# A change to a kernel

A Trainium2 kernel in raw Bass. Each change is traced through the code before it is run; then its result is given, and at the end why.

## The inputs

From the reference program:

~~~python
D_MODEL = 2048
BATCH = 1
SEQ = 256
DEPTH = 1
GDN_HEADS = 8
GDN_HEAD_DIM = 128
GDN_WIDTH = GDN_HEADS * GDN_HEAD_DIM
GDN_CONV = 4
GDN_CHUNK = 64
MOBA_HEADS = 8
MOBA_HEAD_DIM = 128
MOBA_WIDTH = MOBA_HEADS * MOBA_HEAD_DIM
MOBA_BLOCK = 256
MOBA_TOPK = 3
MOBA_QBLOCK = 64
ROPE_THETA = 500000.0
ROPE_DIM = MOBA_HEAD_DIM // 4
D_FF = 5632
FFN_CONV = 3
NORM_EPS = 1e-6
NEG_INF = -1e30
IN_SPLITS = (3 * GDN_WIDTH, GDN_HEADS, GDN_HEADS, GDN_WIDTH, 3 * MOBA_WIDTH, D_MODEL, D_MODEL)
IN_DIM = sum(IN_SPLITS)
DEPTH_2 = 2
D_MIX = D_MODEL
HEAD_DIM = 128
N_HEADS_A = 8
N_HEADS_B = 8
D_A = N_HEADS_A * HEAD_DIM
D_B = N_HEADS_B * HEAD_DIM
IDX_HEADS = 16
IDX_DIM = 64
TOPK_MAX = 256
Q_BLOCK = 128
RET_CHUNK = 128
N_BUCKETS = 32
MAX_EXACT = 16
MAX_DISTANCE = 128
ROPE_BASE = 10000.0
EPS = 1e-6
IN_SIZES = (D_A, HEAD_DIM, HEAD_DIM, D_A, IDX_HEADS * IDX_DIM, IDX_DIM, IDX_HEADS, D_B, D_B, D_B, D_B)
_drawn_inputs = setup_inputs
def setup_inputs(seed=0):
    out = dict(first_inputs(seed))
    for name, value in second_inputs(seed + 1).items():
        if name != "x":
            out[name + "_2"] = value
    return out
def setup_inputs(seed=0):
    import zlib
    import numpy as np
    out = dict(_drawn_inputs(seed))
    spreads = {}
    factors = {'ln1': 4.019,
     'gdn_norm': 7.1,
     'ln2': 3.595,
     'ffn_conv_bias': 6.709,
     'b_mod_2': 2.699,
     'q_norm_gain_2': 8.0,
     'k_norm_gain_2': 8.0,
     'ret_norm_gain_2': 5.429,
     'rel_bias_2': 4.74}
    for name, (base, spread) in spreads.items():
        noise = np.random.default_rng([zlib.crc32(name.encode()), seed]).standard_normal(out[name].shape)
        drawn = base * np.exp(spread * noise) if base else spread * noise
        out[name] = jnp.asarray(drawn.astype(out[name].dtype))
    for name, factor in factors.items():
        out[name] = (out[name] * factor).astype(out[name].dtype)
    return out
~~~

## The kernel

This version passes the check below. Parts that the changes do not touch are left out, as marked.

~~~python
import math
from contextlib import ExitStack
import concourse.bass as bass
from concourse import mybir
import numpy as np
F32 = mybir.dt.float32
BF16 = mybir.dt.bfloat16
F32R = mybir.dt.float32r
I32 = mybir.dt.int32
ALU = mybir.AluOpType
ACT = mybir.ActivationFunctionType
AX = mybir.AxisListType.X
ADD, SUB, MUL, MAX, MIN = ALU.add, ALU.subtract, ALU.mult, ALU.max, ALU.min
D = 2048
S = 256
# ... lines 16 to 69 left out
    h = np.arange(8, dtype=np.float32)
    lg = np.log1p(-np.exp2(-5.0 - h)).astype(np.float32)
    j = np.arange(128)
    out = np.zeros((128, 8, 256), np.float32)
    for hh in range(8):
        d0 = np.arange(256)[None, :] - j[:, None]
        out[:, hh, 0:256] = np.where(d0 >= 0, np.exp(lg[hh] * np.maximum(d0, 0)), 0.0)
    return (out * np.float32(128.0 ** -0.5)).astype(np.float32).reshape(128, 2048)
def thresholds():
    out = list(range(1, 17))
    for b in range(17, 32):
        out.append(int(math.ceil(16.0 * 8.0 ** ((b - 16) / 16.0) - 1e-9)))
    return out
class Signal:
    def __init__(self, sem, by=1):
        self.sem, self.by, self.n, self.at, self.rehearsal = sem, by, 0, {}, True
    def begin(self):
        self.n, self.rehearsal = 0, False
    def step(self, *event):
        self.n += self.by
        self.at[event] = self.n
        return self.sem, self.by
    def after(self, *event):
        return self.sem, self.at.get(event, 1) if self.rehearsal else self.at[event]
class Slot:
    def __init__(self, at, landed=None, last=10 ** 6):
        self.at, self.landed, self.last, self.users = at, landed, last, []
class Mute:
    def __getattr__(self, name):
        return lambda *a, **k: self
class Job:
    def __init__(self, kind, *at):
        self.kind, self.at, self.buf, self.hold = kind, at, {}, {}
        self.ps = self.block = self.half = None
    def now(self):
        j = Job(self.kind, *self.at)
        j.buf, j.hold, j.ps, j.block, j.half = dict(self.buf), dict(self.hold), self.ps, self.block, self.half
        return j
def mid(a, n):
    return a.unsqueeze(1).to_broadcast([a.shape[0], n, a.shape[1]])
def rep(a, n):
    return a.unsqueeze(2).to_broadcast([a.shape[0], a.shape[1], n])
def mm(e, o, l, x, start=True, stop=True):
    return e.matmul(o, l, x, start=start, stop=stop, skip_group_check=True)
def build(nc, t, out):
    ctx = ExitStack()
    with ctx:
        program(nc, t, out, ctx)
PAUSES = {
    "xpose": (6, 1, 1), "setup": (2, 1, 1, 1, 1), "rope": (0, 2, 1), "moba": (1, 1, 1, 4, 2, 1, 1),
    "bd": (4, 2, 8, 3, 1), "ki": (4, 2, 1), "convq": (0, 1, 1, 4, 2, 1), "convk": (0, 1, 1, 4, 2, 1), "rest": (6,), "convv": (0, 1, 1),
    "z": (0, 1), "gdn": (2, 1, 1, 1, 2) + 14 * (2,) + (1, 1, 1, 1, 1, 4, 1, 1), "merge": (0, 0, 1, 1),
    "upg": (0, 1), "upv": (0, 1, 1), "biasin": (3, 1, 1, 1, 1, 1), "bias": (2,) + 12 * (2, 4, 1), "rope2": (12, 2, 2, 1), "modend": (3,),
    "indexer": 7 * (1,) + (5,) + 5 * (1,), "kn": (0, 3, 2, 1), "qn": (0, 1, 2, 1),
    "sparse": (1, 1, 1, 4, 3, 1), "rot": (0, 1), "retain": (4, 2, 2, 3, 4, 1, 1), "glu": (0, 1, 1),
}
PLACES = {
    ('bias',): (2, 2, 4, 1, 2, 4, 6, 0, 4, 1, 2, 4, 1, 2, 4, 1, 2, 4, 1, 2, 4, 1, 2, 4, 1, 2, 4, 1, 2, 4, 1, 2, 4, 1, 2, 4, 1),
    ('convq', 'q', 1): (0, 3, 1, 4, 2, 1),
    ('gdn', 0): (3, 1, 1, 1, 2, 2, 2, 2, 2, 2, 2, 2, 2, 2, 2, 2, 2, 2, 2, 1, 1, 1, 1, 1, 4, 1, 1),
    ('modend', 0, 2): (1,), ('modend', 1, 0): (3,), ('modend', 1, 5): (4,), ('retain', 0, 2): (5, 1, 2, 3, 4, 1, 1),
    ('retain', 0, 3): (4, 2, 2, 3, 5, 0, 1), ('retain', 1, 0): (4, 1, 3, 3, 4, 1, 1),
    ('retain', 1, 3): (4, 5, 2, 3, 4, 1, 1), ('setup',): (2, 2, 0, 1, 1), ('sparse', 0, 1): (4, 1, 1, 4, 3, 1),
    ('sparse', 0, 3): (5, 1, 1, 4, 3, 1), ('xpose', 2, 0): (8, 1, 1), ('xpose', 2, 1): (3, 4, 1),
    ('xpose', 2, 3): (10, 1, 1),
}
MODS = {94: 3, 107: 4, 124: 3, 154: -2, 160: -1, 166: 2}
def pauses(job):
    return PLACES.get((job.kind, *job.at), PAUSES.get(job.kind, ()))
USES = {
    "sumsq": ["+s -s@sumsq.sq"],
    "vt": ["+b -b@vt_act.copy"],
    "setup": ["", "+a -a@setup_act.vt1 +b -b@setup_act.vt2", "+a -a@setup_act.vt3 +b -b@setup_act.vt4",
              "+a -a@setup_act.vt5"],
    "xpose": ["", "+a -a@xpose_act.c0", "+b -b@xpose_act.c1"],
    "xpose0": ["", "+a -a@xpose_dve.c0", "+b -b@xpose_dve.c1"],
    "rope": ["+s", "", "+b +z -b@rope_dve.sin -s@rope_dve.cos&rope_pe.swap -z@rope_dve.sum"],
    "moba": ["+a +b -a@moba_dve.m0 -b@moba_dve.m1", "", "", "", "+c +d -c@moba_act.pt0 -d@moba_act.pt1",
             "+f -f@moba_act.out +s", "-s@moba_dve.lo"],
    "bd": ["+s", "+b", "-b@bd_act.copy1 -s@bd_pe.tr", "+b -b@bd_dve.gcn"],
    "ki": ["+s", "+b", "-b@wi_act.copy1 -s@ki_pe.tr"],
    "convq": ["", "", "+z", "", "+b", "-b@conv_act.root", "-z@conv_dve.inv"],
    "convv": ["", "", "+z", "-z@conv_dve.silu"],
    "z": ["+s", "-s@z_dve.silu"],
    "gdn": ["", "+a -a@gdn_dve.gl", "", "+a +b -a@gdn_dve.at3 -b@gdn_dve.qk3",
            "+a +b -a@gdn_act.vb3 -b@gdn_act.kx3", "+a -a@gdn_act.xx",
            *[s for l in range(1, 7) for s in (f"+a -a@gdn_act.pp{l}",
                                               f"+a -a@gdn_dve.{'xx' if l < 6 else 'xt'}{l}")],
            "+a +b -a@gdn_act.vn -b@gdn_act.wt", "+a -a@gdn_act.ss", "+a +b -a@gdn_act.qs1 -b@gdn_dve.v1",
            "+b -b@gdn_dve.o1", "", "", "", "+a +s -a@gdn_dve.e", "", "-s@gdn_dve.lo"],
    "merge": ["+s", "", "", "", "-s@merge_dve.lo"],
    "upg": ["+z", "", "-z@up_act.silu"],
    "upv": ["+z", "", "", "-z@up_dve.lo"],
    "bias": ["", *[s for i in range(12) for s in ("", "", f"+b -b@bias_act.e{i}")]],
    "indexer": ["+a +b -a@idx_dve.a0 -b@idx_dve.b0",
                *[f"+a +b +s +z -s@idx_dve.b{i} -z@idx_dve.b{i} -a@idx_act.a{i} -b@idx_act.b{i}"
                  for i in range(1, 8)]],
    "kn": ["+s", "+z", "+b", "-b@kn_act.root", "-s@kn_dve.ka -z@kn_dve.ka"],
    "qn": ["+s", "", "+b", "-b@qn_act.root", "-s@qn_dve.inv"],
    "sparse": ["+a +b -a@sp_dve.l01 -b@sp_dve.l11", "", "", "", "+c +d -c@sp_act.pt0 -d@sp_act.pt1",
               "+f -f@sp_act.out"],
    "rot": ["+z", "-z@rot_dve.sum"],
    "retain": ["+s +z +a +b -a@ret_dve.s0 -b@ret_dve.s1", "+c -c@ret_act.out", "", "", "",
               "+f", "-f@ret_act.y1 -s@ret_pe.tr -z@ret_dve.y"],
    "glu": ["+z", "", "", "-z@glu_dve.lo"],
    "oevac": ["+s -s@o_dve.x"],
    "modend": ["", "+b -b@modend_dve.out +c -c@modend_dve.out"],
}
USES["convk"] = USES["convq"]
def program(nc, t, out, ctx):
    def sb(name, shape, dt=F32):
        return ctx.enter_context(nc.sbuf_tensor(name, shape, dt))
    SG_ = {}
    def signal(name, by=1):
        SG_[name] = Signal(ctx.enter_context(nc.semaphore(name)), by)
        return SG_[name]
    def twice(name, shape):
        c = nc.sbuf_tensor(name, shape, F32)
        plain = c.__enter__()
        c.__exit__(None, None, None)
        return plain, sb(name + "_r", shape, F32R)
    bank = [ctx.enter_context(nc.psum_tensor(f"ps{i}", [128, 512], F32)) for i in range(8)]
    hh, hhi = twice("hh", [128, KT, S])
    hlo = sb("hlo", [128, KT, S], F32R)
    cst = sb("cst", [128, NCONST])
# ... lines 195 to 200 left out
    lev = sb("lev", [128, 7, 128], BF16)
# ... lines 202 to 206 left out
    AR, ARR = twice("AR", [128, 20480])
# ... lines 208 to 318 left out
    gdn_pe, gdn_act, gdn_dve, gdn_pool = (signal(f"gdn_{n}") for n in ("pe", "act", "dve", "pool"))
# ... lines 320 to 383 left out
        for seg in range(len(pauses(job)) + 1):
            phase(job, seg)
    def enqueue(q, jobs, seg=0):
# ... lines 387 to 404 left out
    def split_chunk(j):
        kind, b, k, m = chunks[j]
        if kind == "mod":
# ... lines 408 to 413 left out
            if k + m == KT:
                enqueue(short, [Job("modend", b["layer"], b["blk"])])
# ... lines 416 to 472 left out
    def xpose_later(blk):
        enqueue(short, [Job("xpose", norm_now[0], blk)])
# ... lines 475 to 481 left out
        for seg in range(10):
# ... lines 483 to 486 left out
    def evacuate(b):
# ... lines 488 to 503 left out
        for hf, job in enumerate(jobs):
# ... lines 505 to 515 left out
            elif kind != "ga" and len(pauses(job)) > 0:
# ... lines 517 to 560 left out
    def first_norm():
# ... lines 562 to 564 left out
        tiles = [Job("xpose0" if j < 2 else "xpose", 0, j) for j in range(4)]
# ... lines 566 to 578 left out
        for seg in range(1, 10):
# ... lines 580 to 587 left out
        enqueue(short, [Job("setup")])
# ... lines 589 to 605 left out
    def lend_gk0():
        lend_ar("GK0", 2048, "raw", b_up[5], (gdn_pe, ("kt", 0)), (gdn_pe, ("kt", 1)))
    def lend_gk1():
        lend_ar("GK1", 3072, "raw", b_up[7], (gdn_pe, ("kt", 2)), (gdn_pe, ("kt", 3)))
# ... lines 610 to 619 left out
    for blk in range(2):
        b_z1 = add(W1, 3088 + 512 * blk, 512, KT, "TM", "h0", "z", (blk,),
                   None if blk else [lambda: [enqueue(queue, [Job("rest"), Job("gdn", bt)]) for bt in range(2)]])
    qkv(1)
    b_gb = [add(W1, 9232 + 512 * blk, 512, KT, "CM", "h0", "gb", (blk,),
                [launch(Job("gdn", 2), Job("gdn", 3))] if blk == 1 else None) for blk in range(4)]
# ... lines 626 to 640 left out
    def start_bias():
        enqueue(queue, [Job("bias")])
# ... lines 643 to 655 left out
    def layer2(L):
# ... lines 657 to 691 left out
        add(WIN, 1024, 256, KT, "CM", h, "kn", (L,), [launch(Job("indexer", L))])
        add(WIN, 0, 512, KT, "CM", h, "qn", (L, 0))
        add(WIN, 512, 512, KT, "CM", h, "qn", (L, 1))
        for blk in range(2):
            b = add(WIN, 3408 + 512 * blk, 512, KT, "CM", h, "rot", (L, "q", blk),
                [launch(Job("retain", L, 0), Job("retain", L, 1))] if blk
                else [lend_qi, lambda: enqueue(queue, [Job("sparse", L, hp) for hp in range(4)])])
# ... lines 699 to 703 left out
        for blk in range(2):
            b = add(WIN, 1280 + 512 * blk, 512, KT, "CM", h, "glu", (L, "a", blk),
                    [lend_sparse] if blk else [launch(Job("retain", L, 2), Job("retain", L, 3))])
# ... lines 707 to 741 left out
    for i, (at, c) in enumerate(puts):
        by.setdefault(at + MODS.get(i, 0), []).append(c)
# ... lines 744 to 772 left out
    class Gdn:
        def __init__(self, bt):
            self.bt, self.h0 = bt, 2 * bt
            base, sml = lane_use(bt)
            (self.GM, self.AT, self.XT, self.XX, self.PP, self.AL, self.QK, self.VB) = (
                carve(base + 512 * i, 4, 128) for i in range(8))
            self.KX, self.VN, self.WT, self.SS, self.QS, self.O = self.GM, self.AT, self.XX, self.AL, self.PP, self.XT
# ... lines 780 to 822 left out
    def sync_program(e):
# ... lines 824 to 830 left out
        def loads(J, seg):
            e.dma_start(alog, t["gdn_a_log"].rearrange("a h -> (a h)").partition_broadcast(128)).then_inc(*in_rows.step("alog"))
            e.dma_start(dtb, t["gdn_dt_bias"].rearrange("a h -> (a h)").partition_broadcast(128)).then_inc(*in_rows.step("dtb"))
            e.dma_start(levf, t["cst"][:, C_LEV:NLOAD].rearrange("p (l n) -> p l n", l=7)).then_inc(*in_rows.step("lev"))
# ... lines 835 to 865 left out
        def bias_in(J, seg):
            pos2 = t["positions_2"].rearrange("a s -> (a s)")
            if seg == 1:
                e.wait_ge(*bias_pool.after("zero"))
                e.dma_start(PQR, pos2.partition_broadcast(128)).then_inc(*in_bias.step("pos"))
            if 1 <= seg <= 4:
                g = seg - 1
                pp = slice(32 * g, 32 * g + 32)
                e.dma_start(RBP[pp, :], t["rel_bias_2"]).then_inc(*in_bias.step("p", g))
                e.dma_start(RBM[32 * g + 1:32 * g + 32, :], t["rel_bias_2"][0:31, :]).then_inc(*in_bias.step("m", g))
            if seg >= 5:
                for g in (2 * seg - 10, 2 * seg - 9):
                    pp = slice(32 * g, 32 * g + 32)
                    for kb in range(2):
                        e.dma_start(PKC[pp, 32 * kb:32 * kb + 32],
# ... lines 881 to 897 left out
        for what, *a in steps:
            if what == "send":
                send(*a)
            elif what == "phase" and a[0].kind in parts:
                parts[a[0].kind](*a)
        e.wait_ge(*stored.after(1, 3))
    def tensor_program(e):
# ... lines 905 to 954 left out
        def setup(J, seg):
# ... lines 956 to 1033 left out
        def bd_job(J, seg):
            if seg == 1:
                hold(e, J, "b")
                e.wait_ge(*bd_act.after("copy0"))
                for i in range(2):
                    q = e.transpose(pb(J, "b")[:, 16 * i:16 * i + 16], st(J, "s")[0:16, 128 * i:128 * i + 128], ident[0:16, 0:16])
                q.then_inc(*bd_pe.step("tr"))
            if seg == 3:
                hold(e, J, "b")
                e.wait_ge(*bd_dve.after("g"))
                fp(pb(J, "b")[:, 0:16], tri, gd.rearrange("p n c -> p (n c)")).then_inc(*bd_pe.step("sum"))
        def conv(J, seg):
            if seg == 4 and J.at[0] != "v":
                hold(e, J, "b")
                e.wait_ge(*conv_act.after("sq", *J.at))
                for u in range(4):
                    q = fp(pb(J, "b")[:, u:u + 1], st(J, "z")[:, 128 * u:128 * u + 128], ones[:, 0:1])
                q.then_inc(*conv_pe.step("sum", *J.at))
        def gdn(J, seg):
            bt, = J.at
            G = Gdn(bt)
            a, b = (pb(J, n) if n in J.buf else None for n in "ab")
            if seg == 1:
                hold(e, J, "a")
                e.wait_ge(*bd_dve.after("g"))
                for u, h, n, c in G.U:
                    q = fp(quarter(a, u), gd[:, n, h:h + 1].to_broadcast([128, 128]), tri)
                q.then_inc(*gdn_pe.step("row", bt))
            if seg == 3:
                hold(e, J, "a", "b")
                e.wait_ge(*conv_dve.after("inv", "k", bt))
                e.wait_ge(*conv_dve.after("inv", "q", bt))
                for u, h, n, c in G.U:
                    q = fp(quarter(a, u), GK[:, h, c], GK[:, h, c])
                q.then_inc(*gdn_pe.step("kk", bt))
                for u, h, n, c in G.U:
                    q = fp(quarter(b, u), GK[:, h, c], GQ[:, h, c])
                q.then_inc(*gdn_pe.step("kq", bt))
            if seg == 4:
                hold(e, J, "a", "b")
                e.wait_ge(*conv_dve.after("silu", "v", bt))
                for u, h, n, c in G.U:
                    q = e.transpose(quarter(a, u), GV[:, h, c], ident)
                q.then_inc(*gdn_pe.step("vt", bt))
                for u, h, n, c in G.U:
                    q = e.transpose(quarter(b, u), GK[:, h, c], ident)
                q.then_inc(*gdn_pe.step("kt", bt))
            if seg == 5:
                hold(e, J, "a")
                e.wait_ge(*gdn_dve.after("xt0", bt))
                for u in range(4):
                    q = e.transpose(quarter(a, u), G.XT[:, u, :], ident)
                q.then_inc(*gdn_pe.step("xx", bt))
            if 6 <= seg <= 17:
                l = (seg - 4) // 2
                w = 1 << l
                hold(e, J, "a")
                if seg % 2 == 0:
                    e.wait_ge(*gdn_pool.after(f"al{l}", bt))
                    if l == 1:
                        e.wait_ge(*gdn_act.after("xx", bt))
                    else:
                        e.wait_ge(*gdn_dve.after(f"xx{l - 1}", bt))
                    for u in range(4):
                        q = fp(blocked(a[:, 64 * u:64 * u + 64], w), G.AL[:, u, :], halfway(G.XX[:, u, :], 0, w))
                    q.then_inc(*gdn_pe.step(f"pp{l}", bt))
                else:
                    e.wait_ge(*gdn_act.after(f"pp{l}", bt))
                    for u in range(4):
                        q = fp(blocked(a[:, 64 * u:64 * u + 64], w), G.PP[:, u, :], halfway(G.XT[:, u, :], 1, w))
                    if l < 6:
                        for u in range(4):
                            q = fp(blocked(a[:, 256 + 64 * u:320 + 64 * u], w), G.XT[:, u, :], halfway(G.PP[:, u, :], 0, w))
                    q.then_inc(*gdn_pe.step(f"xt{l}", bt))
            if seg == 18:
                hold(e, J, "a", "b")
                e.wait_ge(*gdn_dve.after("xt6", bt))
                e.wait_ge(*gdn_act.after("kx3", bt))
                for u in range(4):
                    q = fp(quarter(a, u), G.XT[:, u, :], G.VB[:, u, :])
                q.then_inc(*gdn_pe.step("vn", bt))
                for q_ in range(2):
                    q = fp(quarter(b, q_), G.KX[:, 2 * q_ + 1, :], G.XT[:, 2 * q_ + 1, :])
                q.then_inc(*gdn_pe.step("wt", bt))
            if seg == 19:
                hold(e, J, "a")
                e.wait_ge(*gdn_act.after("vn", bt))
                for q_ in range(2):
                    q = fp(quarter(a, q_), G.KX[:, 2 * q_, :], G.VN[:, 2 * q_, :])
                q.then_inc(*gdn_pe.step("ss", bt))
            if seg == 20:
                hold(e, J, "a", "b")
                e.wait_ge(*gdn_act.after("ss", bt))
                for q_ in range(2):
                    q = fp(quarter(b, q_), G.WT[:, q_, :], G.SS[:, q_, :])
                q.then_inc(*gdn_pe.step("v1", bt))
                for q_ in range(2):
                    q = fp(quarter(a, q_), GQ[:, G.h0 + q_, 128:256], G.SS[:, q_, :])
                q.then_inc(*gdn_pe.step("qs", bt))
            if seg == 21:
                hold(e, J, "b")
                e.wait_ge(*gdn_dve.after("v1", bt))
                for u in range(4):
                    q = fp(quarter(b, u), G.QK[:, u, :], G.VN[:, u, :])
                q.then_inc(*gdn_pe.step("o", bt))
            if seg == 25:
                hold(e, J, "a")
                e.wait_ge(*gdn_dve.after("og", bt))
                for u in range(4):
                    q = e.transpose(quarter(a, u), G.O[:, u, :], ident)
                q.then_inc(*gdn_pe.step("tr", bt))
        def bias(J, seg):
            if seg > 0 and seg % 3 == 0:
                i = seg // 3 - 1
                b = pb(J, "b")
                hold(e, J, "b")
                e.wait_ge(*bias_dve.after(f"m{i}"))
# ... lines 1151 to 1153 left out
        def indexer(J, seg):
            L, = J.at
            if seg < 8:
# ... lines 1157 to 1159 left out
                for hf, bk in ((0, pb(J, "a")), (1, pb(J, "b"))):
                    pp = slice(64 * hf, 64 * hf + 64)
                    fp(bk[:, 0:128], QI[pp, seg, 0:128], KI[pp, 0:128])
                    q = fp(bk[:, 128:384], QI[pp, seg, 128:256], KI[pp, :])
# ... lines 1164 to 1187 left out
        def sparse(J, seg):
# ... lines 1189 to 1211 left out
        def retain(J, seg):
# ... lines 1213 to 1243 left out
        def modend(J, seg):
# ... lines 1245 to 1256 left out
        parts = {"vt": vt, "setup": setup, "xpose": x_transposed, "xpose0": x_transposed, "norm": norm, "rope": rope,
                 "moba": moba, "bd": bd_job,
                 "convq": conv, "convk": conv, "gdn": gdn, "bias": bias, "indexer": indexer, "ki": ki, "kn": kn, "qn": qn,
                 "sparse": sparse, "retain": retain, "modend": modend}
        for what, *a in steps:
            if what == "gemm":
                gemm_part(*a)
            elif what == "phase" and a[0].kind in parts:
                parts[a[0].kind](*a)
    def scalar_program(e):
        def copy(o, i, scale=1.0):
            return e.activation(o, i, ACT.Copy, scale=scale)
        def fn(o, i, f, bias=None, scale=1.0, acc=None):
            kw = {} if bias is None else {"bias": bias}
# ... lines 1271 to 1302 left out
        def setup(J, seg):
# ... lines 1304 to 1311 left out
            if seg == 4:
                e.wait_ge(*in_rows.after("all"))
                copy(lev[:, :, :], levf).then_inc(*setup_act.step("lev"))
# ... lines 1315 to 1327 left out
        def rstd(J, seg):
            n, = J.at
            e.wait_ge(*rstd_dve.after("both" if n == 2 else "sum", n))
            if n == 2:
                fn(rs2[:, 0:2], rs2[:, 0:2], ACT.Sqrt, bias=epsq_c, scale=1.0 / D).then_inc(*rstd_act.step("root", n))
                fn(rst[:, 0:2], rst[:, 0:2], ACT.Sqrt, bias=eps_c, scale=1.0 / D).then_inc(*rstd_act.step("rootf", n))
            else:
                fn(rst[:, 0:2], rst[:, 0:2], ACT.Sqrt, bias=eps_c, scale=1.0 / D).then_inc(*rstd_act.step("root", n))
# ... lines 1336 to 1341 left out
        def norm(J, seg):
            n, = J.at
            if 1 <= seg <= 8:
# ... lines 1345 to 1349 left out
                else:
                    a = s_[:, 0:256]
                    first(hhi[:, k + 1, :], s_[:, 256:512])
                    fn(hhi[:, k, :], a, ACT.Identity, bias=shp[:, k:k + 1], scale=gsp[:, k:k + 1])
                    fn(a, a, ACT.Identity, bias=modcm[:, n - 2, k:k + 1], scale=gsc[:, k:k + 1]).then_inc(*norm_act.step("hi", n, k))
# ... lines 1355 to 1365 left out
        def exps(J, L0, L1, mcol, rcol, scale, need, sig):
            e.wait_ge(*need)
            for h in range(2):
                fn(L0[:, h, :], L0[:, h, :], ACT.Exp, bias=mcol[:, h:h + 1], scale=scale, acc=rcol[:, h:h + 1])
                q = fn(L1[:, h, :], L1[:, h, :], ACT.Exp, bias=mcol[:, 2 + h:3 + h], scale=scale, acc=rcol[:, 2 + h:3 + h])
# ... lines 1371 to 1395 left out
        def bd_evac(J, seg):
# ... lines 1397 to 1400 left out
            if seg == 2:
# ... lines 1402 to 1408 left out
                fn(tB, tB, ACT.Ln, bias=ones[:, 0:1]).then_inc(*bd_act.step("ln"))
# ... lines 1410 to 1413 left out
        def conv(J, seg):
# ... lines 1415 to 1432 left out
            if seg == 5 and kind != "v":
                e.wait_ge(*conv_pe.after("sum", *J.at))
                root = st(J, "z")[:, 0:4] if kind == "q" else krt[:, 4 * hp:4 * hp + 4]
                fn(root, pb(J, "b")[:, 0:4], ACT.Sqrt, bias=eps512_c if kind == "q" else eps4_c,
# ... lines 1437 to 1446 left out
        def gdn(J, seg):
# ... lines 1448 to 1450 left out
            if seg == 2:
# ... lines 1452 to 1454 left out
                for q_ in range(2):
                    q = fn(G.ekd[:, q_:q_ + 1], gcn[:, 0, G.h0 + q_:G.h0 + q_ + 1], ACT.Exp, bias=G.gl[:, q_:q_ + 1])
                q.then_inc(*gdn_act.step("ek", bt))
            if seg == 4:
                e.wait_ge(*gdn_pe.after("vt", bt))
# ... lines 1460 to 1463 left out
                e.wait_ge(*gdn_pe.after("kt", bt))
# ... lines 1465 to 1468 left out
            if seg == 5:
                e.wait_ge(*gdn_pe.after("xx", bt))
                copy(flat2(G.XX), a[:, :]).then_inc(*gdn_act.step("xx", bt))
            if 6 <= seg <= 17 and seg % 2 == 0:
                l = (seg - 4) // 2
                w = 1 << l
                e.wait_ge(*gdn_pe.after(f"pp{l}", bt))
                e.wait_ge(*gdn_pool.after(f"zero{l}", bt))
                copy(halfway(flat2(G.PP), 0, w), blocked(a[:, 0:256], w)).then_inc(*gdn_act.step(f"pp{l}", bt))
            if seg == 18:
                e.wait_ge(*gdn_pe.after("vn", bt))
                copy(flat2(G.VN), a[:, :]).then_inc(*gdn_act.step("vn", bt))
                e.wait_ge(*gdn_pe.after("wt", bt))
                copy(flat2(G.WT)[:, 0:256], b[:, 0:256]).then_inc(*gdn_act.step("wt", bt))
            if seg == 19:
                e.wait_ge(*gdn_pe.after("ss", bt))
                copy(flat2(G.SS)[:, 0:256], a[:, 0:256]).then_inc(*gdn_act.step("ss", bt))
            if seg == 20:
                e.wait_ge(*gdn_pe.after("qs", bt))
# ... lines 1488 to 1495 left out
            if seg == 23:
                e.wait_ge(*gdn_act.after("oss", bt))
                fn(G.orr, G.oss, ACT.Sqrt, bias=eps_c, scale=1.0 / 128).then_inc(*gdn_act.step("root", bt))
# ... lines 1499 to 1524 left out
        def up(J, seg):
            val, j, hf = J.at
            if seg == 0:
                hold(e, J, "z")
                block_over(J)
                for q_ in range(2):
                    ch = (FT if val else 0) + 4 * j + 2 * hf + q_
                    q = fn(st(J, "z")[:, 256 * q_:256 * q_ + 256], J.ps[hf][:, 256 * q_:256 * q_ + 256], ACT.Identity,
                           bias=col("fbias", ch), scale=col("fconv", 176 + ch))
# ... lines 1534 to 1545 left out
        def bias(J, seg):
# ... lines 1547 to 1577 left out
        def kn(J, seg):
# ... lines 1579 to 1582 left out
            if seg == 3:
# ... lines 1584 to 1586 left out
                fn(st(J, "z")[:, 0:256], pb(J, "b")[:, 0:256], ACT.Sqrt, bias=eps_c).then_inc(*kn_act.step("root", *J.at))
        def qn(J, seg):
# ... lines 1589 to 1594 left out
            if seg == 3:
                e.wait_ge(*qn_pe.after("sum", L, hp))
                fn(st(J, "s")[:, 0:4], pb(J, "b")[:, 0:4], ACT.Sqrt, bias=eps128_c, scale=128.0).then_inc(*qn_act.step("root", L, hp))
        def sparse(J, seg):
# ... lines 1599 to 1611 left out
        def indexer(J, seg):
# ... lines 1613 to 1626 left out
        def retain(J, seg):
# ... lines 1628 to 1638 left out
            if seg == 3:
                mean, var, rs = (ret_sm[hp][:, 4 * i:4 * i + 4] for i in range(3))
                e.wait_ge(*ret_act.after("var", L, hp))
                fn(rs, var, ACT.Sqrt, bias=eps_c, scale=1.0 / 128).then_inc(*ret_act.step("root", L, hp))
# ... lines 1643 to 1661 left out
        parts = {"sumsq": squares, "ahead": ahead, "vt": vt, "setup": setup, "rope2": rope2, "rstd": rstd,
                 "xpose": x_transposed, "norm": norm, "rope": rope, "mv": mv, "moba": moba, "bd": bd_evac, "convq": conv,
                 "convk": conv, "convv": conv, "z": z_evac, "gdn": gdn, "gb": gb, "merge": merge, "upg": up, "upv": up,
                 "bias": bias, "ki": ki, "qi": qi, "vb": vb, "kn": kn, "qn": qn,
                 "indexer": indexer, "sparse": sparse, "rot": rot, "retain": retain, "glu": glu}
        for what, *a in steps:
            if what in ("split", "split1"):
                split(*a)
            elif what == "phase" and a[0].kind in parts:
                parts[a[0].kind](*a)
    def vector_program(e):
        def tt(o, a, b, op):
            return e.tensor_tensor(o, a, b, op)
# ... lines 1675 to 1705 left out
        def modend(J, seg):
# ... lines 1707 to 1753 left out
        def setup(J, seg):
# ... lines 1755 to 1797 left out
        def norm(J, seg):
# ... lines 1799 to 1805 left out
            if 1 <= seg <= 8:
# ... lines 1807 to 1818 left out
                else:
                    tt(pair(s_), hh[:, k:k + 2, :], mid(bc, 2), MUL).then_inc(*norm_dve.step("over", n, k))
# ... lines 1821 to 1828 left out
        def rope(J, seg):
# ... lines 1830 to 1833 left out
            if seg == 1:
# ... lines 1835 to 1837 left out
                tt(d, pair(s_), mid(cs[:, 0, :], 2), MUL).then_inc(*rope_dve.step("cos", name, hp))
            if seg == 2:
# ... lines 1840 to 1842 left out
                tt(z, pair(pb(J, "b")[0:32, :]), mid(cs[0:32, 1, :], 2), MUL).then_inc(*rope_dve.step("sin", name, hp))
                e.wait_ge(*rope_dve.after("sin", name, hp))
                tt(d[0:32, :, :], d[0:32, :, :], z, ADD).then_inc(*rope_dve.step("sum", name, hp))
        def softmax(seg, L0, L1, mcol, rcol, sig, exp_done, scale, at, bias):
# ... lines 1847 to 1854 left out
        def moba(J, seg):
# ... lines 1856 to 1858 left out
            if seg == 0:
# ... lines 1860 to 1862 left out
                tt(L0, pair(pb(J, "a")[:, 0:256]), mid(causal0, 2), ADD).then_inc(*moba_dve.step("m0", hp))
                tt(L1, pair(pb(J, "b")[:, :]), mid(causal, 2), ADD).then_inc(*moba_dve.step("m1", hp))
# ... lines 1865 to 1872 left out
        def bd_job(J, seg):
            if seg == 2:
# ... lines 1875 to 1877 left out
                tt(tA, bd[:, :, 8:16], mid(dtb, 2), ADD).then_inc(*bd_dve.step("z"))
# ... lines 1879 to 1888 left out
                stt(gd, tA, -1.0, mid(alog, 2), MUL, MUL).then_inc(*bd_dve.step("g"))
# ... lines 1890 to 1892 left out
        def conv(J, seg):
# ... lines 1894 to 1898 left out
            if seg == 1:
                e.wait_ge(*conv_act.after("tap", *J.at))
                for i in range(3):
                    sh = 3 - i
                    for q_ in range(2):
                        x_, y_ = J.ps[J.half][:, 256 * q_:256 * q_ + 256], d[:, q_, :]
                        if i:
                            e.wait_ge(*conv_dve.after(f"c{i - 1}", *J.at, q_))
                        q = stt(y_[:, sh:S], x_[:, 0:S - sh], col("conv", 24 * i + ch0 + 2 * hp + q_), y_[:, sh:S], MUL, ADD)
                        if i < 2:
                            q.then_inc(*conv_dve.step(f"c{i}", *J.at, q_))
                        elif q_ == 1:
                            q.then_inc(*conv_dve.step("conv", *J.at))
            if seg == 3:
                dv, z = flat2(d), st(J, "z")
                e.wait_ge(*conv_act.after("tanh", *J.at))
                stt(dv, z, 1.0, dv, ADD, MUL).then_inc(*conv_dve.step("silu", *J.at))
            if seg == 6:
                e.wait_ge(*conv_act.after("root", *J.at))
                root = st(J, "z")[:, 0:4] if kind == "q" else krt[:, 4 * hp:4 * hp + 4]
                e.reciprocal((rq if kind == "q" else rk)[:, 4 * hp:4 * hp + 4], root).then_inc(*conv_dve.step("inv", *J.at))
        def z_silu(J, seg):
            blk, i = J.at
            if seg == 1:
                z_ = ZS[:, i, 512 * blk:512 * blk + 512]
                e.wait_ge(*z_act.after("tanh", blk, i))
                stt(z_, z_, 1.0, st(J, "s"), ADD, MUL).then_inc(*z_dve.step("silu", blk, i))
        def gdn(J, seg):
            bt, = J.at
            G = Gdn(bt)
            a, b = (pb(J, n) if n in J.buf else None for n in "ab")
            hn = lambda v: v.rearrange("p (h n) -> p h n", n=2)
            if seg == 0:
                if bt < 2:
                    e.wait_ge(*moba_pe.after("pv", bt + 2))
                else:
                    e.wait_ge(*gdn_dve.after("lo", bt - 2))
                    e.wait_ge(*gdn_pe.after("tr", bt - 2))
                e.wait_ge(*bd_act.after("eg"))
                e.wait_ge(*conv_dve.after("inv", "k", bt))
                tt(hn(G.bk), bet[:, :, G.h0:G.h0 + 2].rearrange("p n h -> p h n"), hn(G.rk4), MUL).then_inc(*gdn_dve.step("bk0", bt))
                ts(G.vsc, G.krt4, 0.5, MUL)
                e.wait_ge(*gdn_dve.after("bk0", bt))
                tt(G.bk, G.bk, G.rk4, MUL).then_inc(*gdn_dve.step("bk", bt))
                e.wait_ge(*conv_dve.after("inv", "q", bt))
                tt(G.egq, eg[:, 1, G.h0:G.h0 + 2], hn(G.rq4)[:, :, 1], MUL).then_inc(*gdn_dve.step("eq", bt))
            if seg == 1:
                e.wait_ge(*gdn_pe.after("row", bt))
                for u, h, n, c in G.U:
                    q = stt(G.GM[:, u, :], quarter(a, u), gcn[:, n, h:h + 1], gmask, ADD, ADD)
                q.then_inc(*gdn_dve.step("gm", bt))
                e.tensor_copy(G.gl, a[:, :].rearrange("p (a b) -> p a b", a=4)[:, 0:4:2, 127]).then_inc(*gdn_dve.step("gl", bt))
            if seg == 3:
                e.wait_ge(*gdn_act.after("ek", bt))
                e.wait_ge(*gdn_dve.after("bk", bt))
                tt(G.ksc, G.ekd, hn(G.bk)[:, :, 0], MUL).then_inc(*gdn_dve.step("sc", bt))
                e.wait_ge(*gdn_pe.after("kk", bt))
                for u in range(4):
                    q = stt(G.AT[:, u, :], quarter(a, u), G.bk[:, u:u + 1], G.GM[:, u, :], MUL, MUL)
                q.then_inc(*gdn_dve.step("at3", bt))
                e.wait_ge(*gdn_pe.after("kq", bt))
                for u in range(4):
                    q = stt(G.QK[:, u, :], quarter(b, u), G.bk[:, u:u + 1], G.GM[:, u, :], MUL, MUL)
                q.then_inc(*gdn_dve.step("qk3", bt))
            if seg == 4:
                e.wait_ge(*gdn_pool.after("al0", bt))
                tt(G.XT, mid(ident, 4), G.AL, SUB).then_inc(*gdn_dve.step("xt0", bt))
            if 6 <= seg <= 17 and seg % 2 == 1:
                l = (seg - 4) // 2
                w = 1 << l
                e.wait_ge(*gdn_pe.after(f"xt{l}", bt))
                XT1, XX0 = halfway(flat2(G.XT), 1, w), halfway(flat2(G.XX), 0, w)
                tt(XT1, XT1, blocked(a[:, 0:256], w), SUB).then_inc(*gdn_dve.step(f"xt{l}", bt))
                if l < 6:
                    tt(XX0, XX0, blocked(a[:, 256:512], w), SUB).then_inc(*gdn_dve.step(f"xx{l}", bt))
            if seg == 20:
                e.wait_ge(*gdn_pe.after("v1", bt))
                e.wait_ge(*gdn_act.after("vn", bt))
                for q_ in range(2):
                    q = tt(G.VN[:, 2 * q_ + 1, :], G.VN[:, 2 * q_ + 1, :], quarter(b, q_), SUB)
                q.then_inc(*gdn_dve.step("v1", bt))
            if seg == 21:
                o4 = b[:, :].rearrange("p (h n d) -> p h n d", h=2, n=2)
                Ov = G.O.rearrange("p (h n) d -> p h n d", h=2)
                e.wait_ge(*gdn_pe.after("o", bt))
                e.wait_ge(*gdn_act.after("qs1", bt))
                for q_ in range(2):
                    ts(Ov[:, q_, 0, :], o4[:, q_, 0, :], G.rq4[:, 2 * q_:2 * q_ + 1], MUL)
                    q = stt(Ov[:, q_, 1, :], o4[:, q_, 1, :], G.rq4[:, 2 * q_ + 1:2 * q_ + 2], G.QS[:, q_, :], MUL, ADD)
                q.then_inc(*gdn_dve.step("o1", bt))
            if seg == 24:
                e.wait_ge(*gdn_act.after("root", bt))
                e.reciprocal(G.orr, G.orr).then_inc(*gdn_dve.step("inv", bt))
                e.wait_ge(*gdn_dve.after("inv", bt))
                e.wait_ge(*z_dve.after("silu", G.h0 // 4, 1))
                for u, h, n, c in G.U:
                    q = stt(G.O[:, u, :], G.O[:, u, :], G.orr[:, u:u + 1], ZS[:, n, 128 * h:128 * h + 128], MUL, MUL)
                q.then_inc(*gdn_dve.step("og", bt))
            if seg == 25:
                hold(e, J, "s")
                e.wait_ge(*gdn_pe.after("tr", bt))
                ts(st(J, "s"), a[:, :], col("gn", 0), MUL, 0.5, MUL).then_inc(*gdn_dve.step("e", bt))
            if seg == 27:
                e.wait_ge(*gdn_act.after("hi", bt))
                second(YAw[1][bt], st(J, "s"), YAw[0][bt]).then_inc(*gdn_dve.step("lo", bt))
        def yb(J, seg):
            blk, = J.at
            e.wait_ge(*gemm.after(*J.block["end"]))
            e.wait_ge(*gb_act.after("tanh1", blk))
            for hf in range(2):
                g = flat2(GBT[:, 4 * blk + 2 * hf:4 * blk + 2 * hf + 2, :])
                stt(g, g, 1.0, J.ps[hf][:, :], ADD, MUL).then_inc(*yb_dve.step(f"y{hf}", blk))
        def merge(J, seg):
            blk, hf = J.at
            if seg == 1:
                s_ = st(J, "s")
                e.wait_ge(*gemm.after(*J.block["end"]))
                e.wait_ge(*merge_act.after("tanh", blk, hf))
                stt(s_, s_, 1.0, J.ps[hf][:, :], ADD, MUL).then_inc(*merge_dve.step("gate", blk, hf))
                k = 4 * blk + 2 * hf
                e.wait_ge(*merge_dve.after("gate", blk, hf))
                e.wait_ge(*yb_dve.after(f"y{hf}", blk))
                tt(s_, s_, flat2(GBT[:, k:k + 2, :]), ADD).then_inc(*merge_dve.step("sum", blk, hf))
            if seg == 4:
                k = 4 * blk + 2 * hf
# ... lines 2024 to 2073 left out
        def bias(J, seg):
            if seg == 1:
# ... lines 2076 to 2079 left out
                for g in range(4):
                    pp = slice(32 * g, 32 * g + 32)
                    q = e.tensor_copy(RBW[pp, g, :], RBP[pp, :])
# ... lines 2083 to 2089 left out
        def indexer(J, seg):
# ... lines 2091 to 2150 left out
        def sparse(J, seg):
# ... lines 2152 to 2154 left out
            if seg == 0:
# ... lines 2156 to 2160 left out
                tt(L0, B0[:, h0:h0 + 2, :], mid(MN0, 2), ADD).then_inc(*sp_dve.step("l0", L, hp))
                tt(L1, B1[:, h0:h0 + 2, :], mid(MN1, 2), ADD).then_inc(*sp_dve.step("l1", L, hp))
# ... lines 2163 to 2175 left out
        def rot(J, seg):
            L, name, hp = J.at
            if seg == 1:
# ... lines 2179 to 2184 left out
                tt(zv, zv, mid(cs[:, 1, :], 2), MUL).then_inc(*rot_dve.step("x", *J.at))
                tt(d, pair(J.ps[J.half][:, :]), mid(cs[:, 0, :], 2), MUL).then_inc(*rot_dve.step("m", *J.at))
                e.wait_ge(*rot_dve.after("m", *J.at))
                tt(d, d, zv, ADD).then_inc(*rot_dve.step("sum", *J.at))
        def retain(J, seg):
# ... lines 2190 to 2203 left out
                e.wait_ge(*ret_act.after("out", L, hp))
                ts(mean, mean, -1.0 / 128, MUL).then_inc(*ret_dve.step("mean", L, hp))
                e.wait_ge(*ret_dve.after("mean", L, hp))
                tt(sv, sv, rep(mean, 128), ADD).then_inc(*ret_dve.step("x", L, hp))
            if seg == 4:
                e.wait_ge(*ret_act.after("root", L, hp))
                e.reciprocal(var, rs).then_inc(*ret_dve.step("inv", L, hp))
                e.wait_ge(*ret_dve.after("inv", L, hp))
                tt(sv, sv, rep(var, 128), MUL).then_inc(*ret_dve.step("y", L, hp))
        def glu(J, seg):
            L, ab, hp = J.at
            if seg == 1:
                z = st(J, "z")
                e.wait_ge(*(sp_act.after("out", L, hp) if ab == "a" else ret_act.after("y1", L, hp)))
                e.wait_ge(*glu_act.after("silu", *J.at))
                stt(z, z, 2.0, flat2((YAF if ab == "a" else YBF)[:, 2 * hp:2 * hp + 2, :]), MUL, MUL).then_inc(*glu_dve.step("y", *J.at))
            if seg == 3:
                e.wait_ge(*glu_act.after("hi", *J.at))
                if ab == "a" and hp >= 2:
                    e.wait_ge(*ret_pe.after("kq", L, 2))
                    e.wait_ge(*ret_pe.after("kq", L, 3))
                second(Y2w[ab][1][hp], st(J, "z"), Y2w[ab][0][hp]).then_inc(*glu_dve.step("lo", *J.at))
        def oevac(J, seg):
            L, i, blk = J.at
            xs, s_ = X[:, i, 512 * blk:512 * blk + 512], st(J, "s")
            hold(e, J, "s")
            e.wait_ge(*gemm.after(*J.block["end"]))
            e.wait_ge(*modend_dve.after("out", L, 4 + blk // 2))
            stt(s_, J.ps[i][:, :], 0.5, GB[:, 512 * blk:512 * blk + 512], MUL, MUL).then_inc(*o_dve.step("e", L, i, blk))
            e.wait_ge(*o_dve.after("e", L, i, blk))
            if L == 0:
                e.wait_ge(*rstd_dve.after("old", 2))
                stt(xs, xs, rs2[:, 2 + i:3 + i], s_, MUL, ADD).then_inc(*o_dve.step("x", L, i, blk))
            else:
                tt(xs, xs, s_, ADD).then_inc(*o_dve.step("x", L, i, blk))
        for i, v in enumerate((EPS, 4 * EPS, 512 * EPS, 128 * EPS)):
            e.memset(sm[:, 12 + i:13 + i], v)
        q = e.memset(epsq_c, EPS * EPS)
        q.then_inc(*eps_set.step("all"))
        parts = {"modend": modend, "angles": angles, "setup": setup, "rope2": rope2, "rstd": rstd, "xpose0": x_transposed, "norm": norm,
                 "rope": rope, "moba": moba, "bd": bd_job, "convq": conv, "convk": conv, "convv": conv, "z": z_silu,
                 "gdn": gdn, "yb": yb, "merge": merge, "resid": resid, "half": half, "down": down, "upg": up, "upv": up, "bias": bias,
                 "indexer": indexer, "kn": kn, "qn": qn, "sparse": sparse, "rot": rot,
                 "retain": retain, "glu": glu, "oevac": oevac}
        for what, *a in steps:
            if what in ("split", "split2"):
                split(*a)
            elif what == "mod":
                mod_part(*a)
            elif what == "phase" and a[0].kind in parts:
                parts[a[0].kind](*a)
    def pool_program(e):
        def tt(o, a, b, op):
            return e.tensor_tensor(o, a, b, op)
        def gdn(J, seg):
            bt, = J.at
            G = Gdn(bt)
            if seg == 3:
                e.wait_ge(*gdn_dve.after("at3", bt))
                tt(G.AL, G.AT, mid(lev[:, 0, :], 4), MUL).then_inc(*gdn_pool.step("al0", bt))
            if seg == 5:
                e.wait_ge(*gdn_dve.after("xt0", bt))
                tt(G.AL, G.AT, mid(lev[:, 1, :], 4), MUL).then_inc(*gdn_pool.step("al1", bt))
            if seg == 5 or (seg % 2 == 1 and 7 <= seg <= 15):
                l = (seg - 3) // 2
                if l > 1:
                    e.wait_ge(*gdn_pe.after(f"xt{l - 1}", bt))
                e.memset(flat2(G.PP), 0.0).then_inc(*gdn_pool.step(f"zero{l}", bt))
            if 6 <= seg <= 14 and seg % 2 == 0:
                l = (seg - 4) // 2
                e.wait_ge(*gdn_pe.after(f"pp{l}", bt))
                tt(G.AL, G.AT, mid(lev[:, l + 1, :], 4), MUL).then_inc(*gdn_pool.step(f"al{l + 1}", bt))
        def bias_in(J, seg):
            if seg == 0:
                e.wait_ge(*normed(1))
                e.memset(RBM, 0.0)
                e.memset(RBW, 0.0).then_inc(*bias_pool.step("zero"))
        def bias(J, seg):
            if seg % 3 == 1 and seg < 37:
                i = seg // 3
                qt, kb = ((0, 0), (1, 0), (1, 1))[i // 4]
                jh = i % 4
                e.wait_ge(*(bias_dve.after("w") if i == 0 else bias_dve.after(f"m{i - 1}")))
                tt(REL, mid(PQR[:, 128 * qt:128 * qt + 128], 8),
                   rep(PKC[:, 32 * kb + 8 * jh:32 * kb + 8 * jh + 8], 128), ADD).then_inc(*bias_pool.step(f"rel{i}"))
        def kn(J, seg):
            if seg == 1:
                s_, z = st(J, "s")[:, 0:256], st(J, "z")[:, 0:256]
                hold(e, J, "z")
                e.wait_ge(*kn_act.after("copy", *J.at))
                tt(z, s_, s_, MUL).then_inc(*kn_pool.step("sq", *J.at))
        parts = {"gdn": gdn, "biasin": bias_in, "bias": bias, "kn": kn}
        for what, *a in steps:
            if what == "phase" and a[0].kind in parts:
                parts[a[0].kind](*a)
    for engine in (sync_program, tensor_program, scalar_program, vector_program, pool_program):
        engine(Mute())
    for s in SG_.values():
        s.begin()
    block = ctx.enter_context(nc.Block())
    @block.sync
    def _(e):
        sync_program(e)
    @block.tensor
    def _(e):
        tensor_program(e)
    @block.scalar
    def _(e):
        scalar_program(e)
    @block.vector
    def _(e):
        vector_program(e)
    @block.gpsimd
    def _(e):
        pool_program(e)
_INS = ["x", "positions", "ln1", "w_in", "gdn_conv", "gdn_a_log", "gdn_dt_bias", "gdn_norm", "w_branch_a",
        "w_branch_b", "w_out", "ln2", "w_up", "ffn_conv", "ffn_conv_bias", "w_down", "final_norm", "c_2",
        "positions_2", "rel_bias_2", "norm_gain_2", "w_mod_2", "b_mod_2", "w_in_2", "q_norm_gain_2",
        "k_norm_gain_2", "ret_norm_gain_2", "w_out_2"]
def kernel(**inputs):
    import numpy as _np
    import concourse.bacc as _bacc
    from concourse import mybir as _mybir
    from concourse.bass_utils import run_bass_kernel_spmd as _run
    nc = _bacc.Bacc("TRN2", target_bir_lowering=False, num_devices=1, dynamic_dma_scratch_size=256)
    arrays, aps = {}, {}
    for name in _INS:
        a = _np.ascontiguousarray(inputs[name])
        arrays[f"in_{name}"] = a
# ... lines 2333 to 2340 left out
~~~

## The check

Each version is built for the chip and then run in the instruction-level simulator with its race detector on. The run must end, and the outputs must be finite and agree with the reference within bounds. A version can fail by a data race, a semaphore race, a deadlock, NaN or inf, wrong values, a read of memory that it has not written, or a refusal by the build. The simulator fills memory that was never written with NaN and refuses most reads of bytes that still belong to an earlier tile.

## Change 1, to the kernel above

~~~diff
--- before.py
+++ after.py
@@ -1089,7 +1089,7 @@
                 w = 1 << l
                 hold(e, J, "a")
                 if seg % 2 == 0:
-                    e.wait_ge(*gdn_pool.after(f"al{l}", bt))
+                    e.wait_ge(*gdn_dve.after(f"al{l}", bt))
                     if l == 1:
                         e.wait_ge(*gdn_act.after("xx", bt))
                     else:
@@ -1960,9 +1960,17 @@
                 for u in range(4):
                     q = stt(G.QK[:, u, :], quarter(b, u), G.bk[:, u:u + 1], G.GM[:, u, :], MUL, MUL)
                 q.then_inc(*gdn_dve.step("qk3", bt))
+                e.wait_ge(*gdn_dve.after("at3", bt))
+                tt(G.AL, G.AT, mid(lev[:, 0, :], 4), MUL).then_inc(*gdn_dve.step("al0", bt))
             if seg == 4:
-                e.wait_ge(*gdn_pool.after("al0", bt))
+                e.wait_ge(*gdn_dve.after("al0", bt))
                 tt(G.XT, mid(ident, 4), G.AL, SUB).then_inc(*gdn_dve.step("xt0", bt))
+                e.wait_ge(*gdn_dve.after("xt0", bt))
+                tt(G.AL, G.AT, mid(lev[:, 1, :], 4), MUL).then_inc(*gdn_dve.step("al1", bt))
+            if 6 <= seg <= 14 and seg % 2 == 0:
+                l = (seg - 4) // 2
+                e.wait_ge(*gdn_pe.after(f"pp{l}", bt))
+                tt(G.AL, G.AT, mid(lev[:, l + 1, :], 4), MUL).then_inc(*gdn_dve.step(f"al{l + 1}", bt))
             if 6 <= seg <= 17 and seg % 2 == 1:
                 l = (seg - 4) // 2
                 w = 1 << l
@@ -2258,21 +2266,14 @@
         def gdn(J, seg):
             bt, = J.at
             G = Gdn(bt)
-            if seg == 3:
-                e.wait_ge(*gdn_dve.after("at3", bt))
-                tt(G.AL, G.AT, mid(lev[:, 0, :], 4), MUL).then_inc(*gdn_pool.step("al0", bt))
-            if seg == 5:
-                e.wait_ge(*gdn_dve.after("xt0", bt))
-                tt(G.AL, G.AT, mid(lev[:, 1, :], 4), MUL).then_inc(*gdn_pool.step("al1", bt))
             if seg == 5 or (seg % 2 == 1 and 7 <= seg <= 15):
                 l = (seg - 3) // 2
                 if l > 1:
                     e.wait_ge(*gdn_pe.after(f"xt{l - 1}", bt))
+                    e.wait_ge(*gdn_pool.after(f"zero{l - 1}", bt))
+                elif bt > 1:
+                    e.wait_ge(*gdn_pool.after("zero6", bt - 2))
                 e.memset(flat2(G.PP), 0.0).then_inc(*gdn_pool.step(f"zero{l}", bt))
-            if 6 <= seg <= 14 and seg % 2 == 0:
-                l = (seg - 4) // 2
-                e.wait_ge(*gdn_pe.after(f"pp{l}", bt))
-                tt(G.AL, G.AT, mid(lev[:, l + 1, :], 4), MUL).then_inc(*gdn_pool.step(f"al{l + 1}", bt))
         def bias_in(J, seg):
             if seg == 0:
                 e.wait_ge(*normed(1))
~~~

### Trace

1. The hunks, in order.
 - PE `gdn`, even segments 6 to 16: the wait for `al{l}` moves from `gdn_pool` to `gdn_dve`.
 - DVE `gdn` segment 3: adds a wait on `at3` and a multiply into `G.AL` (`al0`), reading `G.AT` and `lev`.
 - DVE segment 4: the `al0` wait becomes `gdn_dve`. After `xt0`, a wait and a multiply into `G.AL` (`al1`) are added.
 - DVE even segments 6 to 14: wait `pp{l}`, then write `al{l+1}`.
 - Pool: the three AL blocks and their waits on `at3`, `xt0` and `pp{l}` go. The memset of `G.PP` stays and gains waits on Pool's own `zero` events.

2. Names and trips of the AL chain. PE segment 6 has l=1 and waits `al1`, which DVE now steps in segment 4. DVE segment 6 waits `pp1` and steps `al2`; PE segment 8 waits `al2`. In the middle, DVE segment 10 (l=3) steps `al4`, needed by PE segment 12. Last, DVE segment 14 (l=5) steps `al6`, needed by PE segment 16. Every name PE asks for has a writer, and `lev` is indexed 0 to 6 against its 7 planes.

3. Can the added DVE waits close a cycle? DVE segment 6 waits for `pp1`. PE needs `al1` (DVE segment 4) and `xx` (ACT segment 5, from PE's transpose after `xt0`). All of these precede DVE segment 6. For l=3, PE `pp3` needs `al3` from DVE segment 8 and `xx2` from DVE segment 9, both earlier than segment 10. No back edge appears in these lines.

4. Does any AL write overtake a reader? `al1` overwrites what `xt0` read, and `e.wait_ge(*gdn_dve.after("xt0", bt))` stands between. `al2` overwrites what the `pp1` matmuls read, and DVE waits on `pp1`. `G.SS` shares AL, but ACT writes it at segment 19, after the chain `xt6`, `vn`, `ss`. `G.VN` shares AT; the last AT read is `al6`, and PE needs `al6` before `pp6` and hence before `xt6` and `vn`. These accesses are ordered by data.

5. Operands of the new DVE multiplies: AT is fp32 in SBUF and `lev` is BF16 in SBUF, with output to SBUF. The Trainium skill says VectorE computes in fp32 internally and converts streams on load. The AT write in segment 3 has the explicit `at3` wait, which matters because the skill warns that same-engine read-after-write is unsafe without a semaphore.

6. Now the memset on Pool. Before, segment 5 ran `e.wait_ge(*gdn_dve.after("xt0", bt))` ahead of `al1` and then `zero1`. That wait also covered `zero1`: l is (5-3)//2 = 1, so the `l > 1` branch is skipped. What did it carry? DVE reaches `xt0` only after its segment 0, which waits `moba_pe` `("pv", bt + 2)` for bt<2, or `gdn_dve` `lo` and `gdn_pe` `tr` of bt-2 otherwise. The removed `at3` wait in segment 3 carried the same.

7. Trip bt=0, segment 5, after the change: l=1, so no `xt` wait, and `bt > 1` is false, so no wait at all. The memset of PP is the first gdn instruction on Pool. PP is a `carve` at base + 2048, presumably in the large `AR` buffer. The DVE segment 0 wait on `pv` says that lane bytes still serve moba until then. Nothing printed orders `zero1` of bt 0 after moba's use. The exact overlap of PP with moba's buffers is in left-out lines.

8. Trip bt=2, segment 5: the only wait is `gdn_pool.after("zero6", bt - 2)`, that is `zero6` of bt 0. That event is on Pool itself and is stepped at segment 15. Does it follow the last use of PP by bt 0? No. ACT waits for `zero6` and then writes PP with the `pp6` copy at segment 16; PE reads PP at segment 17. `self.QS` is also PP: it is filled by ACT at segment 20 and read by DVE at segment 21 in `G.QS[:, q_, :]`. All of these come after `zero6`. That bt and bt-2 share a lane follows from DVE's `lo`/`tr` waits for bt-2, though `lane_use` is left out.

9. Could another Pool instruction hold `zero1` back? Between `zero6` of bt 0 and `zero1` of bt 2, Pool may issue bt 1's memsets, which from `zero2` on wait on PE `xt{l-1}` of bt 1. If bt 0 and bt 1 run strictly one after the other, `zero6` of bt 1 would transitively cover bt 0's tail. The scheduling code is left out. Under serial order `zero1` of bt 3 would likewise be covered by `zero6` of bt 2. If the two lanes interleave, `zero1` of bts 2 and 3 is open. In either case `zero1` of bt 0 stays without any wait.

10. Later memsets: `zero2` waits for `xt1`, whose matmuls read PP, so PE's reads are finished. ACT's copy waits for `zero{l}` before writing. For l from 2 to 6 the order holds. The `zero{l-1}` wait is Pool on Pool and adds no cross-engine order.

11. Semaphore counts: only Pool steps `gdn_pool` and only DVE steps `gdn_dve`, and both are recounted in the rehearsal. No shared-increment fault shows in the printed lines.

12. Weighing. The AL move is sound. The fault is `zero1`: the deleted `xt0` wait was the only order between the first PP memset of a batch and the lane's previous users. Pool can run far ahead, so the memset is unordered with moba's use of the lane for bt 0 and 1, or with `pp6`/`QS` of bt-2 for bt 2 and 3. Wrong values could follow too, but the race detector should meet the unordered accesses first. The forecast is a data race.

Verdict before the run: it fails with a data race (chance of passing: 9 in 100).

### Result

The version failed with a data race.

~~~text
RaceCondition: Single-core race (core 0)
WRITE(AR) without proper synchronization with prior op WRITE(AR) which is Pool instruction #18, but this WRITE is only synchronized with Pool instructions through #15.
Prior Instruction I-25838 :  PL Memset wait:S[gdn_pool]>=11 out=[dt.float32@AR_set+18432:[[20480, 128], [1, 512]]] mode=Const constant=0  update:S[gdn_pool]++1
Current Instruction I-17554 : ACT Activation wait:S[gdn_pool]>=11 out=[dt.float32@AR_set+18432:[[20480, 128], [128, 4], [1, 64]]] in=[dt.float32@ps7_set:[[512, 128], [1, 256]], 0, 1, 0] func=ActivationFunctionType.Copy  update:S[gdn_act]++1
~~~

## Trying a fix

Step 8 found it. The Activation with 4 runs of 64 at `AR_set+18432` is a `pp6` copy, waiting `gdn_pool` 11 for `zero6`; Pool #18, waiting 11 too, is the lane's next `zero1`, likely trips 1 and 3. `zero1` needs `xt0` back, which also mends step 7's trips.

~~~diff
--- before.py
+++ after.py
@@ -2272,6 +2272,6 @@
                     e.wait_ge(*gdn_pe.after(f"xt{l - 1}", bt))
                     e.wait_ge(*gdn_pool.after(f"zero{l - 1}", bt))
-                elif bt > 1:
-                    e.wait_ge(*gdn_pool.after("zero6", bt - 2))
+                else:
+                    e.wait_ge(*gdn_dve.after("xt0", bt))
                 e.memset(flat2(G.PP), 0.0).then_inc(*gdn_pool.step(f"zero{l}", bt))
         def bias_in(J, seg):
~~~

DVE steps `xt0` only after its segment 0 waited for `lo` and `tr` of bt-2, or for moba's `pv`, so `zero1` now follows the `pp6` copy and the `QS` read. The dropped `zero6` wait is implied by that chain. `xt0` belongs to segment 4, before Pool's segment 5, so no cycle is expected. The remaining risk is a hidden fault in the moved AL multiplies, such as the order of `lev`, which looks small. Chance of passing: 90 in 100.

The patched version passed the check.

The run confirms that `xt0` ahead of `zero1` removes the race; the patched version was not run on a chip. It cures the fault with an order the passing kernel had, and keeps the AL work on DVE. It gives up Pool's freedom to zero `G.PP` before DVE's `xt0`. That it mends step 7's trips is not shown: whether PP overlaps moba's buffers rests on left-out lines. No other printed memset of PP needs mending.

## Why change 1 failed

The message names two writes of the same bytes, the `pp6` copy and the next memset, with no order that puts the memset after the copy; `zero6` only permits the old batch's last uses of PP. In the passing kernel Pool first met `at3` in segment 3 and `xt0` in segment 5. The Trainium skill's architecture page also calls unsynchronised access by independent engines a real hazard, so a chip could lose zeros or `pp6`/`QS` data.

The trace in hindsight. The forecast before the run was right, and step 8 decided it. Step 12 is false where it calls the deleted `xt0` wait "the only order"; the removed `at3` wait in Pool segment 3 carried the same order, as step 6 itself states. Step 9 left interleaving open because the schedule is left out: `zero6` at 11 settles it, since serial batches would put it at 6 or 12 for batches 0 and 1. Step 7's first-batch case against moba rests on left-out buffer overlaps and is not shown by the message; the patched version orders it too, through `xt0`. The lane sharing in step 8 was inferred; the common address AR+18432 confirms it.

To carry over. When work moves off an engine, list the waits that leave with it and check each instruction that stays behind them, above all a first write into a buffer reused from an earlier batch. A replacement wait on the same engine's own earlier event does not by itself show that other engines have finished with the bytes.
